# A change to a kernel

A Trainium2 kernel in raw Bass. Each change is traced through the code before it is run; then its result is given, and at the end why.

## The inputs

From the reference program:

~~~python
D_MODEL = 1024
BATCH = 1
SEQ = 1024
DEPTH = 1
SB_HEADS = 8
SB_HEAD_DIM = D_MODEL // SB_HEADS
SB_WIDTH = SB_HEADS * SB_HEAD_DIM
SB_BLOCK = 128
HG_HEADS = 8
HG_KEY_DIM = 128
HG_VAL_DIM = D_MODEL // HG_HEADS
HG_KEY_WIDTH = HG_HEADS * HG_KEY_DIM
HG_VAL_WIDTH = HG_HEADS * HG_VAL_DIM
HG_CHUNK = 64
N_BRANCHES = 2
RMS_EPS = 1e-6
IN_WIDTHS = (SB_WIDTH, SB_WIDTH, SB_WIDTH, SB_WIDTH,
             HG_KEY_WIDTH, HG_KEY_WIDTH, HG_VAL_WIDTH, HG_VAL_WIDTH,
             N_BRANCHES * D_MODEL)
IN_WIDTH = sum(IN_WIDTHS)
kernel_name = "hybrid_stickbreak_hgrn2_gated"
_drawn_inputs = setup_inputs
def setup_inputs(seed: int = 0) -> dict:
    key = jax.random.key(seed)
    ks = jax.random.split(key, 11)
    f32 = jnp.float32
    x = jax.random.normal(ks[0], (BATCH, SEQ, D_MODEL), f32)
    norm_g = 1.0 + 0.02 * jax.random.normal(ks[1], (DEPTH, D_MODEL), f32)
    w_in = jax.random.normal(ks[2], (DEPTH, D_MODEL, IN_WIDTH), f32) * D_MODEL ** -0.5
    b_gate = 0.1 * jax.random.normal(ks[3], (DEPTH, N_BRANCHES * D_MODEL), f32)
    lb_logits = 0.5 * jax.random.normal(ks[4], (DEPTH + 1, HG_HEADS, HG_KEY_DIM), f32)
    hg_norm_g = 1.0 + 0.02 * jax.random.normal(ks[5], (DEPTH, HG_HEADS, HG_VAL_DIM), f32)
    w_sb_proj = jax.random.normal(ks[6], (DEPTH, SB_WIDTH, D_MODEL), f32) * SB_WIDTH ** -0.5
    w_hg_proj = jax.random.normal(ks[7], (DEPTH, HG_VAL_WIDTH, D_MODEL), f32) * HG_VAL_WIDTH ** -0.5
    w_out = jax.random.normal(ks[8], (DEPTH, D_MODEL, D_MODEL), f32) * D_MODEL ** -0.5
    final_norm_g = 1.0 + 0.02 * jax.random.normal(ks[9], (D_MODEL,), f32)
    return {"x": x, "norm_g": norm_g, "w_in": w_in, "b_gate": b_gate, "lb_logits": lb_logits,
            "hg_norm_g": hg_norm_g, "w_sb_proj": w_sb_proj, "w_hg_proj": w_hg_proj,
            "w_out": w_out, "final_norm_g": final_norm_g}
def setup_inputs(seed=0):
    import zlib
    import numpy as np
    out = dict(_drawn_inputs(seed))
    spreads = {}
    factors = {'norm_g': 4.786,
     'b_gate': 4.224,
     'lb_logits': 3.246,
     'hg_norm_g': 8.0,
     'final_norm_g': 2.849}
    for name, (base, spread) in spreads.items():
        noise = np.random.default_rng([zlib.crc32(name.encode()), seed]).standard_normal(out[name].shape)
        drawn = base * np.exp(spread * noise) if base else spread * noise
        out[name] = __import__('jax').numpy.asarray(drawn.astype(out[name].dtype))
    for name, factor in factors.items():
        out[name] = (out[name] * factor).astype(out[name].dtype)
    return out
~~~

## The kernel

This version passes the check below. Parts that the changes do not touch are left out, as marked.

~~~python
from contextlib import ExitStack
import concourse.bass as bass
from concourse import mybir
F32 = mybir.dt.float32
F32R = mybir.dt.float32r
I32 = mybir.dt.int32
ACT = mybir.ActivationFunctionType
ALU = mybir.AluOpType
P = 128
D = 1024
S = 1024
KT = D // P
NT = S // P
HEADS = 8
HALF = S // 2
QUAD = KT // 2
# ... lines 17 to 23 left out
IDENT_MADE = 2
EARLIER_MADE = 8
CONSTANTS = EARLIER_MADE + 2 * MASKED
# ... lines 27 to 37 stand in the diff
QK_PAIR, VZ_PAIR, QF_PAIR, IZ_PAIR, GATE_PAIR = range(5)
N_HEAD_PAIRS = HEADS * len(HEAD_PAIRS)
N_GATE_PANELS = 2 * D // P
# ... lines 41 to 43 left out
PAIR_POINTS = 2 * PRODUCTS
# ... lines 45 to 58 left out
OUT_COLUMNS = (2, 3, 0, 1, 4, 5, 6, 7)
# ... lines 60 to 71 left out
def need(engine, semaphore, value):
    if isinstance(value, int) and value <= 0:
        return
# ... lines 75 to 81 stand in the diff
    with ctx:
        def sem(name):
            return ctx.enter_context(nc.semaphore(name))
        KB = 1024
        BLOCK = 4 * KB
        BASE = (nc.sbuf_base + 31) // 32 * 32
        def place(name, offset, free, dt=F32):
            return nc.alloc_sbuf_tensor_at(name, [P] + list(free), dt, offset=BASE + offset)
# ... lines 90 to 100 stand in the diff
        b_hi = place("b_hi", W + 8 * KB, [PRODUCTS, QUAD, P], F32R)
        b_lo = place("b_lo", W + 22 * KB, [PRODUCTS, QUAD, P], F32R)
        b_sum = place("b_sum", W + 22 * KB, [PRODUCTS, QUAD, P])
# ... lines 104 to 107 left out
        def block_at(i):
            return REST + i * BLOCK + (32 if i > 12 else 0) + (32 if i > 14 else 0)
        u2 = place("u2", block_at(0), [HALF])
        u3 = place("u3", block_at(0) + 2 * KB, [HALF])
        z_out = place("z_out", block_at(1), [S])
        v_tok = place("v_tok", block_at(2), [NT, P])
        k_hi = place("k_hi", block_at(3), [S], F32R)
        k_lo = place("k_lo", block_at(4), [S], F32R)
        k_raw = place("k_raw", block_at(4), [S])
        q_hi = place("q_hi", block_at(5), [S], F32R)
        q_lo = place("q_lo", block_at(6), [S], F32R)
        q_raw = place("q_raw", block_at(6), [S])
# ... lines 120 to 136 left out
        turn_in = place("turn_in", block_at(15), [S])
        scT = place("scT", block_at(16), [S])
        qk_lo = place("qk_lo", block_at(16), [S], F32R)
        at = block_at(17)
        ident = place("ident", at, [P])
# ... lines 142 to 160 stand in the diff
            return block_at(5 + 2 * e + part) if e < 6 else (2 * (e - 6) + part) * BLOCK
        def tiles(name, of, dt=F32):
# ... lines 163 to 188 left out
        banks = ctx.enter_context(nc.psum_tensor("banks", [P, 8, HALF], F32))
        pj = [banks[:, 0, :], banks[:, 1, :]]
        hb = banks[:, 4:6, :].rearrange("p a n -> p (a n)")
        turned = banks[:, 6, :]
# ... lines 193 to 199 stand in the diff
        rms_x = sem("rms_x")
        rstd_ready = sem("rstd_ready")
        xn_ready = sem("xn_ready")
# ... lines 203 to 211 stand in the diff
        w_loaded = sem("w_loaded")
        other_loaded = sem("other_loaded")
        raw_sum = sem("raw_sum")
        hi_ready = sem("hi_ready")
        w_ready = sem("w_ready")
        product_done = sem("product_done")
        block_taken = sem("block_taken")
        first_taken = sem("first_taken")
        p1_copied = sem("p1_copied")
        c12_step = sem("c12_step")
        k_hi_ready = sem("k_hi_ready")
        q_hi_ready = sem("q_hi_ready")
        qk_split = sem("qk_split")
# ... lines 225 to 297 left out
        def halfs(t, b):
            return t[:, b * HALF:(b + 1) * HALF]
        def quarter(t, i):
            return t[:, i * S // 4:(i + 1) * S // 4]
        def flat(t):
            return t[:, :, :].rearrange("p k n -> p (k n)")
        def part_of(b, s):
            return b[:, s, :, :].rearrange("p k e -> p (k e)")
# ... lines 306 to 312 stand in the diff
            return osb_in[e], 32
        def ohg_loads(e):
# ... lines 315 to 320 stand in the diff
        def out_bank(g):
            return banks[:, (g + 2) % 8, :]
# ... lines 323 to 325 left out
            return wo_hi[:, column - 4, :, :], wo_lo[:, column - 4, :, :]
        @block.sync
# ... lines 328 to 339 stand in the diff
                load_pair(4 * h + pair, [group * D + h * P for group in HEAD_PAIRS[pair]])
            def load_gate_pair(g):
                if g == 1:
                    sp.wait_ge(qk_done, 8 * HEADS)
# ... lines 344 to 347 left out
                raw, loaded, _ = gate_raw(g)
# ... lines 349 to 369 left out
            def store_gate(g, i):
                sp.wait_ge(gate_made[i], g + 1)
                sp.dma_start(gate_d[2 * g + i], gate_out[i][:, :]).then_inc(gate_stored[i], 16)
            def load_panel(t, source, first):
                if isinstance(t, int) and t < 2:
                    sp.wait_ge(raw_sum, 4 * (N_PAIRS - 1))
                else:
# ... lines 377 to 394 stand in the diff
            with sp.Fori(0, HEADS - 2) as i:
                step(i + 1, True)
                load_head_pair(i + 2, 0)
# ... lines 398 to 440 left out
        def _(pool):
# ... lines 442 to 475 left out
            pool.wait_ge(const_made, made)
            def tt(dst, a, b, op):
                return nc.gpsimd.tensor_tensor(dst, a, b, op)
            def split(n, order, s, raw):
                place_in = order.index(s) + 1
# ... lines 481 to 487 stand in the diff
                pool.wait_ge(raw_sum, 4 * n + RAW_T5)
                tt(t2[:, :, :].rearrange("p k e -> p (k e)"), raw_block(1, 1, raw), part_of(b_sum, P5), ALU.subtract).then_inc(raw_sum, 1)
            def sum_t4(n, raw=w_raw):
                pool.wait_ge(raw_sum, 4 * n + RAW_T6)
                tt(part_of(b_sum, P4), raw_block(1, 0, raw), t2[:, :, :].rearrange("p k e -> p (k e)"), ALU.subtract).then_inc(raw_sum, 1)
# ... lines 493 to 515 stand in the diff
                sum_t7(n, raw)
                split(n, SPLIT_ORDER, P7, part_of(b_sum, P7))
                freed(n, P5)
# ... lines 519 to 524 left out
                split(n, SPLIT_ORDER, P2, raw_block(1, 0, raw))
                freed(n, P3)
                split(n, SPLIT_ORDER, P3, raw_block(1, 1, raw))
# ... lines 528 to 536 stand in the diff
                pool.wait_ge(panel_hi, t + 1)
                nc.gpsimd.tensor_tensor(lo, w_raw[:, t % 2, :, :], hi.bitcast(F32), ALU.subtract).then_inc(panel_ready, 1)
            for t in range(HG_PANEL0 + KT - 1):
                if t < 2:
                    pool.wait_ge(product_done, PRODUCTS * (N_PAIRS - 1) + (P7 if t == 0 else P2) + 1)
                split_panel(t, w_hi[:, t % 2, :, :], w_lo[:, t % 2, :, :])
            for e in range(KT):
                if e == 2:
                    split_panel(LAST_HG_PANEL, w_hi[:, 1, :, :], w_lo[:, 1, :, :])
                hi, lo = out_weights(OUT_COLUMNS[e])
                split_panel(out_panel(e), hi, lo)
        @block.scalar
        def _(act):
            def copy(dst, src):
                return nc.scalar.activation(dst, src, ACT.Copy)
            act.wait_ge(const_made, IDENT_MADE)
            nc.scalar.activation(square_dump[:, 0:P], ident[:, :], ACT.Sqrt).then_inc(ss_done, 1)
            def norm_tiles(first, n):
                for i in range(first, first + n):
                    act.wait_ge(x_in[i], 16)
                    act.wait_ge(ss_done, i + 1)
                    nc.scalar.activation(square_dump[:, :], x_tok[:, i, :], ACT.Square,
                                         accum_out=rstd[:, i:i + 1]).then_inc(ss_done, 1)
                    act.wait_ge(ss_done, i + 2)
                    nc.scalar.activation(rstd[:, i:i + 1], rstd[:, i:i + 1], ACT.Sqrt, scale=1.0 / D, bias=EPS).then_inc(rms_x, 1)
            def raw_operand(s, raw=w_raw):
                return {P1: raw_block(0, 0, raw), P2: raw_block(1, 0, raw), P3: raw_block(1, 1, raw), P4: part_of(b_sum, P4),
# ... lines 564 to 607 stand in the diff
                act.wait_ge(product_done, PRODUCTS * n + 1)
                act.wait_ge(block_taken, 5 * n - 2)
                copy(u3[:, :], pair_bank(pair, P1)).then_inc(p1_copied, 1)
            def pair_point(pair, n, p, next_raw=(), last=False):
                if p == 1:
                    split(n, P4)
                    copy_p1(pair, n)
                following = {6: P1, 7: P7, 9: P6, 10: P5, 11: P2, 12: P3}
                if p in following and not last:
                    split(n + 1, following[p], *next_raw)
# ... lines 618 to 671 left out
            def high_part(h, i):
                hi, raw, made = ((qk_hi, scT, 1), (pair_hi, pair_raw, 2), (quad_hi, quad_raw, 4))[i]
# ... lines 674 to 676 left out
                nc.scalar.activation(hi[:, :], raw[:, :], ACT.Copy, scale=float(P)).then_inc(part_hi, 1)
            def first_half(h, attend):
                a = h - 1
# ... lines 680 to 688 stand in the diff
                    if u == PAIR_POINTS + 9:
                        act.wait_ge(product_done, PRODUCTS * n + P2 + 1)
                        need(act, tok_done, 4 * h)
# ... lines 692 to 701 left out
            def second_half(h):
                for u in range(POINTS):
# ... lines 704 to 731 left out
                    if u == 15:
                        act.wait_ge(block_taken, 5 * (4 * h + 2) + 5)
                        act.wait_ge(first_taken, 4 * h + 3)
                        need(act, hg_norm, h)
                        nc.scalar.activation(scT[:, :], hq[:, :], ACT.Sigmoid).then_inc(hq_sig, 1)
                    if u in FINISH_AT:
# ... lines 738 to 746 stand in the diff
                second_half(i + 1)
            def make_gate(g, i, cols, src):
                return nc.scalar.activation(gate_out[i][:, cols], src, ACT.Sigmoid, bias=bg[:, 2 * g + i:2 * g + i + 1])
            def finish_gate(g):
                act.wait_ge(block_taken, 5 * (N_HEAD_PAIRS + g) + 5)
# ... lines 752 to 857 left out
            for i in range(NT):
# ... lines 859 to 862 left out
                nc.scalar.activation(rstd[:, i:i + 1], rstd[:, i:i + 1], ACT.Sqrt, scale=1.0 / D, bias=left_ss[:, i:i + 1]).then_inc(res_rms, 1)
        @block.vector
        def _(dve):
# ... lines 866 to 873 stand in the diff
                    v.tensor_scalar(x_tok[:, i, :], x_tok[:, i, :], rstd[:, i:i + 1], None, ALU.mult).then_inc(xn_ready, 1)
            def low_part(s, k, g, made):
# ... lines 876 to 905 stand in the diff
            def take(n, taken, products, dst, bank, other):
                dve.wait_ge(product_done, PRODUCTS * n + products)
                if taken:
                    dve.wait_ge(block_taken, 5 * n + taken)
                tt(dst, bank, other, ALU.add).then_inc(block_taken, 1)
            def take_u2(pair, n):
                dve.wait_ge(p1_copied, n + 1)
                take(n, 0, P6 + 1, u2[:, :], pair_bank(pair, P6), u3[:, :])
            def take_u3(pair, n):
                take(n, 1, P7 + 1, u3[:, :], pair_bank(pair, P7), u2[:, :])
            def take_c22(pair, n, h=None):
                second = {QK_PAIR: k_raw, VZ_PAIR: z_out, QF_PAIR: forget, IZ_PAIR: z_out}
                if pair < GATE_PAIR:
                    dst = second[pair]
                else:
                    dst = gate_out[1]
                if pair == VZ_PAIR:
                    need(dve, z_stored, 32 * h)
                if pair == IZ_PAIR:
                    dve.wait_ge(z_stored, 32 * h + 16)
                take(n, 2, P5 + 1, halfs(dst, 1), pair_bank(pair if pair < GATE_PAIR else n, P5), u3[:, :])
            def take_c12(pair, n):
                dst = (k_raw, z_out, forget, z_out, gate_out[1])[pair]
                take(n, 3, P3 + 1, halfs(dst, 0), pair_bank(pair if pair < GATE_PAIR else n, P3), u2[:, :])
# ... lines 930 to 940 left out
            def k_low(h):
                dve.wait_ge(k_hi_ready, h + 1)
                tt(k_lo[:, :], k_raw[:, :], k_hi[:, :].bitcast(F32), ALU.subtract).then_inc(qk_split, 1)
            def q_low(h):
                dve.wait_ge(q_hi_ready, h + 1)
                tt(q_lo[:, :], q_raw[:, :], q_hi[:, :].bitcast(F32), ALU.subtract).then_inc(qk_split, 1)
# ... lines 947 to 1105 left out
            def second_half(h, attended_before):
# ... lines 1107 to 1128 left out
                take_c22(IZ_PAIR, n + 1, h)
                prepare_quads(h)
                low_products(h, 1)
# ... lines 1132 to 1160 stand in the diff
                first_half(i + 1, 4 * i + 4, (QK_PAIR, VZ_PAIR), True)
                second_half(i + 1, True)
            dve.wait_ge(pv_done, 8 * HEADS)
            dve.wait_ge(z_stored, 32 * HEADS)
# ... lines 1165 to 1278 left out
        def _(pe):
            mm = nc.tensor.matmul
            pe.wait_ge(const_made, IDENT_MADE)
# ... lines 1282 to 1291 stand in the diff
                return last
            def product_waits(n, s):
                if s == P1:
                    pe.wait_ge(w_ready, PRODUCTS * n + 1)
# ... lines 1296 to 1312 left out
            def project(parity, n, p):
                s = p // 2
                if p % 2 == 0:
                    product_waits(n, s)
                last = multiply(pair_bank(parity, s), s, range(2 * (p % 2), 2 * (p % 2) + 2), s <= P5)
                if p % 2 == 1:
                    last.then_inc(product_done, 1)
            def tile(t, n):
                return t[:, n * P:(n + 1) * P]
            def turn_tokens():
                for bank, first in ((attended, 0), (turned, 4)):
                    for i in range(4):
                        last = nc.tensor.transpose(tile(bank, i), tile(turn_in, first + i), ident[:, :])
                    last.then_inc(tok_done, 1)
# ... lines 1327 to 1332 stand in the diff
                bank, n_banks, m = score_banks(j)
                for c in range(n_banks):
                    for z, (q, k) in enumerate(((q_hi, k_hi), (q_hi, k_lo), (q_lo, k_hi))):
                        last = mm(banks[:, bank + c, 0:m], tile(q, j), k[:, c * m:(c + 1) * m], start=z == 0, stop=z == 2)
# ... lines 1337 to 1436 left out
            def first_half(h):
                for u in range(POINTS):
                    pair = u // PAIR_POINTS
                    project(pair, 4 * h + pair, u % PAIR_POINTS)
                    hg_pieces(h - 1, u)
            def second_half(h):
                for u in range(POINTS):
# ... lines 1444 to 1450 left out
                        attend_sb(h, PV_AT[u])
                    if u in TURN_AT and not turned_first(*TURN_AT[u]):
# ... lines 1453 to 1487 stand in the diff
                second_half(i + 1)
            for g in range(N_GATE_PAIRS):
                for p in range(PAIR_POINTS):
# ... lines 1491 to 1552 left out
~~~

## The check

Each version is built for the chip and then run in the instruction-level simulator with its race detector on. The run must end, and the outputs must be finite and agree with the reference within bounds. A version can fail by a data race, a semaphore race, a deadlock, NaN or inf, wrong values, a read of memory that it has not written, or a refusal by the build. The simulator fills memory that was never written with NaN and refuses most reads of bytes that still belong to an earlier tile.

## Change 1, to the kernel above

~~~diff
--- before.py
+++ after.py
@@ -27,11 +27,12 @@
 SB_Q, SB_K, SB_V, SB_Z, HG_Q, HG_F, HG_I, HG_Z, GATES = range(9)
 P1, P6, P7, P5, P2, P3, P4 = range(7)
 PRODUCTS = 7
-FIRST_ORDER = (P1, P2, P4, P5, P7, P6, P3)
+SECOND_ORDER = (P1, P2, P4, P7, P6, P5, P3)
 PAIR_BANKS = ((0, 1, 2, 3), (1, 0, 3, 2))
-FIRST_BANKS = {P1: 0, P2: 1, P4: 4, P5: 3, P7: 2, P6: 5, P3: 6}
+SECOND_BANKS = {P1: 4, P2: 5, P4: 6, P7: 7, P6: 2, P5: 4, P3: 3}
 SPLIT_ORDER = (P1, P7, P6, P5, P2, P3, P4)
-FIRST_SPLIT_ORDER = (P1, P2, P4, P5, P7, P6, P3)
+FIRST_BLOCKS = ((0, 0), (1, 0), (0, 1), (1, 1))
+SECOND_SPLIT_ORDER = (P1, P2, P4, P5, P7, P6, P3)
 SPLITS_BEFORE = {s: max(SPLIT_ORDER.index(t) for t in range(s + 1)) + 1 for s in range(PRODUCTS)}
 RAW_T7, RAW_T5, RAW_T6, RAW_T4 = range(1, 5)
 HEAD_PAIRS = ((SB_Q, SB_K), (SB_V, SB_Z), (HG_Q, HG_F), (HG_I, HG_Z))
@@ -75,7 +76,9 @@
     engine.wait_ge(semaphore, value)
 def products_before(n, s):
     if isinstance(n, int) and n == 0:
-        return FIRST_ORDER.index(s) + 1
+        return PRODUCTS
+    if isinstance(n, int) and n == 1:
+        return PRODUCTS + SECOND_ORDER.index(s) + 1
     return PRODUCTS * n + s + 1
 def build(nc, x, norm_g, w_in, b_gate, lb_logits, hg_norm_g, w_sb, w_hg, w_out, final_g, out):
     ctx = ExitStack()
@@ -90,11 +93,13 @@
         OPERAND = 16 * KB
         a_hi = [place(f"a_hi{s}", s * OPERAND, [QUAD, HALF], F32R) for s in range(PRODUCTS)]
         a_lo = [place(f"a_lo{s}", s * OPERAND + 8 * KB, [QUAD, HALF], F32R) for s in range(PRODUCTS)]
+        raw_a11 = place("raw_a11", P7 * OPERAND, [QUAD, HALF])
+        raw_s3 = place("raw_s3", P7 * OPERAND + 8 * KB, [QUAD, HALF])
+        raw_a21 = place("raw_a21", P5 * OPERAND, [QUAD, HALF])
         raw_s1 = place("raw_s1", P5 * OPERAND + 8 * KB, [QUAD, HALF])
-        raw_a11 = place("raw_a11", P7 * OPERAND + 8 * KB, [QUAD, HALF])
-        raw_a22 = place("raw_a22", P6 * OPERAND + 8 * KB, [QUAD, HALF])
-        raw_a12 = place("raw_a12", P3 * OPERAND + 8 * KB, [QUAD, HALF])
-        raw_a21 = place("raw_a21", P3 * OPERAND, [QUAD, HALF])
+        raw_s2 = place("raw_s2", P6 * OPERAND + 8 * KB, [QUAD, HALF])
+        a21_hi = place("a21_hi", P3 * OPERAND, [QUAD, HALF], F32R)
+        a21_lo = place("a21_lo", P3 * OPERAND + 8 * KB, [QUAD, HALF], F32R)
         W = PRODUCTS * OPERAND
         w_raw = place("w_raw", W, [2, KT, P])
         w_other = place("w_other", W + 38 * KB + 3 * BLOCK, [2, KT, P])
@@ -142,19 +147,23 @@
         mean_w = place("mean_w", at + 512, [P], F32R)
         level_mask = place("level_mask", at + 1024, [MASKED, P // 2])
         at += 1024 + MASKED * 256
-        ng = place("ng", at, [KT])
-        lb = place("lb", at + 32, [HEADS])
-        one_m_lb = place("one_m_lb", at + 64, [HEADS])
-        hgn = place("hgn", at + 96, [HEADS])
-        bg = place("bg", at + 128, [N_GATE_PANELS])
+        small = place("small", at, [6 * KT])
+        ng, lb_low, lb_high, hgn, bg = (small[:, i * KT:(i + n) * KT] for i, n in ((0, 1), (1, 1), (2, 1), (3, 1), (4, 2)))
         chunk_total = place("chunk_total", at + 192, [NT])
         left_ss = place("left_ss", at + 192, [NT])
         rstd = place("rstd", at + 224, [NT])
-        lb_in = place("lb_in", at + 256, [2, HEADS])
+        lb = place("lb", at + 256, [HEADS])
+        one_m_lb = place("one_m_lb", at + 288, [HEADS])
         earlier = place("earlier", at + 320, [P], F32R)
         ident_r = place("ident_r", at + 832, [P], F32R)
         x_tok = place("x_tok", block_at(3), [NT, D])
         earlier_raw = place("earlier_raw", block_at(11), [P])
+        small_rows = place("small_rows", block_at(11) + 512, [P])
+        b22_hi = place("b22_hi", block_at(12), [QUAD, P], F32R)
+        b22_lo = place("b22_lo", block_at(15), [QUAD, P], F32R)
+        raw_a12 = place("raw_a12", block_at(13), [QUAD, HALF])
+        raw_s4 = raw_a12
+        first_out = place("first_out", block_at(1), [4, HALF])
         square_dump = place("square_dump", block_at(16), [D])
         gate_out = [place("gate_out0", block_at(1), [S]), place("gate_out1", block_at(2), [S])]
         def own_tile(e, part):
@@ -193,7 +202,11 @@
         attended = banks[:, 7, :]
         x_in = [sem(f"x_in{i}") for i in range(NT)]
         small_in = sem("small_in")
-        ng_in = sem("ng_in")
+        small_turned = sem("small_turned")
+        small_ready = sem("small_ready")
+        first_panel = [sem("first_panel0"), sem("first_panel1")]
+        first_copied = sem("first_copied")
+        first_rows_done = sem("first_rows_done")
         const_made = sem("const_made")
         rounded = sem("rounded")
         ss_done = sem("ss_done")
@@ -203,9 +216,14 @@
         xT_done = sem("xT_done")
         a_hi_ready = sem("a_hi_ready")
         a_ready = sem("a_ready")
+        a2_hi_ready = sem("a2_hi_ready")
+        a2_ready = sem("a2_ready")
         a_raw_ready = sem("a_raw_ready")
         a_back = sem("a_back")
-        a_sum = sem("a_sum")
+        s3_made = sem("s3_made")
+        s2_made = sem("s2_made")
+        s1_made = sem("s1_made")
+        s4_made = sem("s4_made")
         s_hi_ready = sem("s_hi_ready")
         s_ready = sem("s_ready")
         lb_step = sem("lb_step")
@@ -306,7 +324,7 @@
         def raw_block(rows, panel, raw=w_raw):
             return raw[:, panel, rows * QUAD:(rows + 1) * QUAD, :].rearrange("p k e -> p (k e)")
         def gate_raw(g):
-            return (w_raw, w_loaded, 32 * (N_HEAD_PAIRS + 1 + g // 2)) if g % 2 == 0 else (w_other, other_loaded, 32 * (g // 2 + 1))
+            return (w_raw, w_loaded, 32 * (N_HEAD_PAIRS + g // 2)) if g % 2 == 0 else (w_other, other_loaded, 32 * (g // 2 + 1))
         def by_rows(w):
             return w.rearrange("(k p) e -> p k e", p=P)
         def osb_loads(e):
@@ -315,6 +333,9 @@
             return ohg_in[e % 2], 32 * (e // 2 + 1)
         def xT_bank(g):
             return banks[:, g if g < KT else 2 + (g - KT) % 6, :]
+        def first_weights(rows, panel):
+            s = {(0, 0): P7, (0, 1): P6, (1, 0): P3}.get((rows, panel))
+            return (b22_hi, b22_lo) if s is None else (b_hi[:, s, :, :], b_lo[:, s, :, :])
         def pair_bank(n, s):
             r1, r6, r7, r5 = PAIR_BANKS[n % 2]
             return banks[:, {P1: r1, P6: r6, P7: r7, P5: r5, P2: r1, P3: r5, P4: r7}[s], :]
@@ -328,12 +349,13 @@
         def _(sp):
             def load_x(i):
                 sp.dma_start(x_tok[:, i, :], x[0, i * P:(i + 1) * P, :]).then_inc(x_in[i], 16)
-            def load_small(dst, src):
-                sp.dma_start(dst, src).then_inc(small_in, 16)
+            def load_small(row, n, src):
+                sp.dma_start(small_rows[row:row + n, :], src).then_inc(small_in, 16)
             def load_pair(n, columns):
                 if isinstance(n, int) and n == 1:
                     sp.wait_ge(w_ready, PRODUCTS)
-                need(sp, raw_sum, 4 * n)
+                else:
+                    sp.wait_ge(raw_sum, 4 * n)
                 for i in range(2):
                     sp.dma_start(w_raw[:, i, :, :], by_rows(w_in[0])[:, :, bass.ds(columns[i], P)]).then_inc(w_loaded, 16)
             def load_head_pair(h, pair):
@@ -377,18 +399,18 @@
                     sp.wait_ge(panel_ready, t - 1)
                 sp.dma_start(w_raw[:, t % 2, :, :],
                              by_rows(source)[:, :, bass.ds(first, P)]).then_inc(panel_loaded[t % 2], 16)
-            for i in range(NT // 2):
+            load_x(0)
+            load_small(0, KT, norm_g[0].rearrange("(k p) -> k p", p=P))
+            load_small(KT, KT, lb_logits[0])
+            load_small(2 * KT, KT, lb_logits[1])
+            load_small(3 * KT, KT, hg_norm_g[0])
+            load_small(4 * KT, 2 * KT, b_gate[0].rearrange("(k p) -> k p", p=P))
+            for i in range(1, NT // 2):
                 load_x(i)
-            with nc.allow_non_contiguous_dma(reason="gains and biases, one value to a partition"):
-                sp.dma_start(ng[:, :], norm_g[0].rearrange("(k p) -> p k", p=P)).then_inc(ng_in, 16)
-            load_head_pair(0, 0)
+            for i in range(2):
+                sp.dma_start(w_raw[:, i, :, :], by_rows(w_in[0])[:, :, HEAD_PAIRS[0][i] * D:HEAD_PAIRS[0][i] * D + P]).then_inc(first_panel[i], 16)
             for i in range(NT // 2, NT):
                 load_x(i)
-            with nc.allow_non_contiguous_dma(reason="gains and biases, one value to a partition"):
-                load_small(lb_in[:, 0, :], lb_logits[0].rearrange("h p -> p h"))
-                load_small(lb_in[:, 1, :], lb_logits[1].rearrange("h p -> p h"))
-                load_small(hgn[:, :], hg_norm_g[0].rearrange("h p -> p h"))
-                load_small(bg[:, :], b_gate[0].rearrange("(k p) -> p k", p=P))
             step(0, False)
             load_head_pair(1, 0)
             store_z(0, 3, hz_d)
@@ -481,7 +503,7 @@
                 pool.wait_ge(hi_ready, PRODUCTS * n + place_in)
                 tt(part_of(b_lo, s), raw, part_of(b_hi, s).bitcast(F32), ALU.subtract).then_inc(w_ready, 1)
             def sum_t7(n, raw=w_raw):
-                tt(part_of(b_sum, P7), raw_block(1, 1, raw), raw_block(0, 1, raw), ALU.subtract).then_inc(raw_sum, 1)
+                tt(part_of(b_sum, P7), raw_block(0, 1, raw), raw_block(1, 1, raw), ALU.subtract).then_inc(raw_sum, 1)
             def sum_t5(n, raw=w_raw):
                 tt(part_of(b_sum, P5), raw_block(0, 1, raw), raw_block(0, 0, raw), ALU.subtract).then_inc(raw_sum, 1)
             def sum_t6(n, raw=w_raw):
@@ -493,23 +515,34 @@
             def freed(n, s):
                 pool.wait_ge(product_done, products_before(n - 1, s))
             t2_flat = t2[:, :, :].rearrange("p k e -> p (k e)")
-            pool.wait_ge(w_loaded, 32)
-            split(0, FIRST_SPLIT_ORDER, P1, raw_block(0, 0))
-            split(0, FIRST_SPLIT_ORDER, P2, raw_block(1, 0))
-            sum_t7(0)
-            sum_t5(0)
-            sum_t6(0)
-            sum_t4(0)
-            split(0, FIRST_SPLIT_ORDER, P4, part_of(b_sum, P4))
-            split(0, FIRST_SPLIT_ORDER, P5, part_of(b_sum, P5))
+            for i, (rows, panel) in enumerate(FIRST_BLOCKS):
+                pool.wait_ge(hi_ready, i + 1)
+                hi, lo = first_weights(rows, panel)
+                tt(lo.rearrange("p k e -> p (k e)"), raw_block(rows, panel), hi.rearrange("p k e -> p (k e)").bitcast(F32),
+                   ALU.subtract).then_inc(w_ready, 1 if i < 3 else 4)
             for i, (dst, s) in enumerate(((raw_a11, P1), (raw_a12, P2))):
                 pool.wait_ge(a_ready, QUAD * (i + 1))
                 tt(flat(dst), flat(a_hi[s]).bitcast(F32), flat(a_lo[s]).bitcast(F32), ALU.add).then_inc(a_back, 1)
-            split(0, FIRST_SPLIT_ORDER, P7, part_of(b_sum, P7))
-            split(0, FIRST_SPLIT_ORDER, P6, t2_flat)
-            split(0, FIRST_SPLIT_ORDER, P3, raw_block(1, 1))
+            def second_split(s, raw):
+                split(1, SECOND_SPLIT_ORDER, s, raw)
+            pool.wait_ge(w_loaded, 32)
+            second_split(P1, raw_block(0, 0))
+            second_split(P2, raw_block(1, 0))
+            tt(part_of(b_sum, P5), raw_block(0, 1), raw_block(0, 0), ALU.subtract).then_inc(raw_sum, 5)
+            pool.wait_ge(raw_sum, 5)
+            tt(t2_flat, raw_block(1, 1), part_of(b_sum, P5), ALU.subtract).then_inc(raw_sum, 1)
+            pool.wait_ge(raw_sum, 6)
+            tt(part_of(b_sum, P4), raw_block(1, 0), t2_flat, ALU.subtract).then_inc(raw_sum, 1)
+            second_split(P4, part_of(b_sum, P4))
+            second_split(P5, part_of(b_sum, P5))
+            pool.wait_ge(first_rows_done, 1)
+            tt(part_of(b_sum, P7), raw_block(0, 1), raw_block(1, 1), ALU.subtract).then_inc(raw_sum, 1)
+            second_split(P7, part_of(b_sum, P7))
+            second_split(P6, t2_flat)
+            pool.wait_ge(product_done, PRODUCTS)
+            second_split(P3, raw_block(1, 1))
             def prepare(n, raw=w_raw, loaded=w_loaded, count=None):
-                pool.wait_ge(loaded, 32 * n + 32 if count is None else count)
+                pool.wait_ge(loaded, 32 * n if count is None else count)
                 freed(n, P1)
                 split(n, SPLIT_ORDER, P1, raw_block(0, 0, raw))
                 freed(n, P7)
@@ -528,9 +561,9 @@
                 freed(n, P4)
                 sum_t4(n, raw)
                 split(n, SPLIT_ORDER, P4, part_of(b_sum, P4))
-            prepare(1)
-            with pool.Fori(0, N_HEAD_PAIRS - 2) as i:
-                prepare(i + 2)
+            prepare(2)
+            with pool.Fori(0, N_HEAD_PAIRS - 3) as i:
+                prepare(i + 3)
             for g in range(N_GATE_PAIRS):
                 prepare(N_HEAD_PAIRS + g, *gate_raw(g))
             def split_panel(t, hi, lo):
@@ -564,44 +597,91 @@
                         P5: part_of(b_sum, P5), P6: t2[:, :, :].rearrange("p k e -> p (k e)"), P7: part_of(b_sum, P7)}[s]
             def made_by(s):
                 return {P4: RAW_T4, P5: RAW_T5, P6: RAW_T6, P7: RAW_T7}.get(s, 0)
-            def split_first(s):
-                act.wait_ge(w_loaded, 32)
-                need(act, raw_sum, made_by(s))
+            def split_first(i):
+                rows, panel = FIRST_BLOCKS[i]
+                act.wait_ge(first_panel[panel], 16)
+                copy(first_weights(rows, panel)[0].rearrange("p k e -> p (k e)"), raw_block(rows, panel)).then_inc(hi_ready, 1 if i < 3 else 4)
+            def split_second(s):
+                if s in (P1, P2, P3):
+                    act.wait_ge(w_loaded, 32)
+                else:
+                    act.wait_ge(raw_sum, {P5: 5, P6: 6, P4: 7, P7: 8}[s])
+                if s in (P7, P6):
+                    act.wait_ge(first_rows_done, 1)
+                if s == P3:
+                    act.wait_ge(product_done, PRODUCTS)
                 copy(part_of(b_hi, s), raw_operand(s)).then_inc(hi_ready, 1)
             def split(n, s, raw=w_raw, loaded=w_loaded, count=None):
                 if made_by(s):
                     act.wait_ge(raw_sum, 4 * n + made_by(s))
                 else:
-                    act.wait_ge(loaded, 32 * n + 32 if count is None else count)
+                    act.wait_ge(loaded, 32 * n if count is None else count)
                 act.wait_ge(product_done, products_before(n - 1, s))
                 copy(part_of(b_hi, s), raw_operand(s, raw)).then_inc(hi_ready, 1)
+            def first_high(k):
+                act.wait_ge(xT_done, k + 1)
+                nc.scalar.activation(a_hi[P1 if k < QUAD else P2][:, k % QUAD, :], xT_bank(k), ACT.Copy,
+                                     scale=ng[:, k:k + 1]).then_inc(a_hi_ready, 1)
+            def second_high(k):
+                act.wait_ge(xT_done, KT + k + 1)
+                hi = a21_hi if k < QUAD else a_hi[P4]
+                nc.scalar.activation(hi[:, k % QUAD, :], xT_bank(KT + k), ACT.Copy, scale=ng[:, k:k + 1]).then_inc(a2_hi_ready, 1)
+            def take_first(i, done):
+                act.wait_ge(product_done, done)
+                copy(first_out[:, i, :], banks[:, i % 2 if i in (0, 3) else 1 - i % 2, :]).then_inc(first_copied, 1)
+            def sum_high(s, raw, made):
+                act.wait_ge(made, QUAD if s != P3 else 1)
+                if s == P3:
+                    act.wait_ge(product_done, PRODUCTS)
+                copy(flat(a_hi[s]), flat(raw)).then_inc(s_hi_ready, 1)
             norm_tiles(0, 4)
+            split_first(0)
+            split_first(1)
+            act.wait_ge(small_ready, 1)
+            for k in range(4):
+                first_high(k)
+            split_first(2)
+            split_first(3)
+            norm_tiles(4, 1)
+            first_high(4)
+            first_high(5)
+            norm_tiles(5, 1)
+            first_high(6)
+            first_high(7)
+            norm_tiles(6, 2)
             act.wait_ge(const_made, EARLIER_MADE)
             copy(earlier[:, :], earlier_raw[:, :]).then_inc(rounded, 1)
             copy(ident_r[:, :], ident[:, :]).then_inc(rounded, 1)
-            split_first(P1)
-            split_first(P2)
-            act.wait_ge(ng_in, 16)
-            for k in range(KT):
-                act.wait_ge(xT_done, k + 1)
-                nc.scalar.activation(a_hi[P1 if k < QUAD else P2][:, k % QUAD, :], xT_bank(k), ACT.Copy,
-                                     scale=ng[:, k:k + 1]).then_inc(a_hi_ready, 1)
-            norm_tiles(4, 4)
-            for s in FIRST_SPLIT_ORDER[2:]:
-                split_first(s)
+            split_second(P1)
+            split_second(P2)
+            take_first(0, 1)
+            for k in range(QUAD):
+                second_high(k)
+                nc.scalar.activation(raw_a21[:, k, :], xT_bank(KT + k), ACT.Copy, scale=ng[:, k:k + 1]).then_inc(a_raw_ready, 1)
+                if k == 2:
+                    take_first(2, 2)
+            split_second(P4)
+            split_second(P5)
+            for k in range(QUAD, KT):
+                second_high(k)
+            sum_high(P7, raw_s3, s3_made)
+            split_second(P7)
+            split_second(P6)
+            sum_high(P6, raw_s2, s2_made)
+            sum_high(P5, raw_s1, s1_made)
+            take_first(1, 3)
+            take_first(3, PRODUCTS)
+            split_second(P3)
+            act.wait_ge(product_done, products_before(1, P1))
+            copy(u3[:, :], banks[:, SECOND_BANKS[P1], :]).then_inc(p1_copied, 2)
+            sum_high(P3, raw_s4, s4_made)
+            act.wait_ge(xT_done, 2 * KT)
+            copy(k_hi[:, :], first_out[:, 2:4, :].rearrange("p a n -> p (a n)")).then_inc(k_hi_ready, 1)
+            copy(q_hi[:, :], first_out[:, 0:2, :].rearrange("p a n -> p (a n)")).then_inc(q_hi_ready, 1)
             act.wait_ge(lb_step, 1)
-            nc.scalar.activation(lb[:, :], lb_in[:, 0, :], ACT.Sigmoid).then_inc(lb_step, 1)
-            for k in range(KT):
-                g = KT + k
-                act.wait_ge(xT_done, g + 1)
-                raw = raw_a21 if k < QUAD else raw_a22
-                nc.scalar.activation(raw[:, k % QUAD, :], xT_bank(g), ACT.Copy, scale=ng[:, k:k + 1]).then_inc(a_raw_ready, 1)
-                if k >= QUAD:
-                    nc.scalar.activation(a_hi[P4][:, k % QUAD, :], xT_bank(g), ACT.Copy,
-                                         scale=ng[:, k:k + 1]).then_inc(a_hi_ready, 1)
-            for s, raw, sums in ((P5, raw_s1, 1), (P7, raw_a11, 2), (P6, raw_a22, 3), (P3, raw_a12, 4)):
-                act.wait_ge(a_sum, sums if s != P3 else 4)
-                copy(flat(a_hi[s]), flat(raw)).then_inc(s_hi_ready, 1)
+            nc.scalar.activation(lb[:, :], lb_low, ACT.Sigmoid).then_inc(lb_step, 1)
+            for t in SPLIT_ORDER[:-1]:
+                split(2, t)
             def take_c11(n, dst):
                 copy(halfs(dst, 0), pair_bank(n, P1)).then_inc(first_taken, 1)
             def copy_p1(pair, n):
@@ -680,9 +760,8 @@
                 for u in range(POINTS):
                     pair, p = u // PAIR_POINTS, u % PAIR_POINTS
                     n = 4 * h + pair
-                    if not (isinstance(h, int) and h == 0 and pair == 0 and p == 1):
-                        pair_point(pair, n, p)
-                    if u == 9 and (not isinstance(h, int) or h > 0):
+                    pair_point(pair, n, p)
+                    if u == 9:
                         act.wait_ge(product_done, PRODUCTS * n + P2 + 1)
                         need(act, sb_stored, 16 * h)
                         take_c11(pair, q_raw)
@@ -738,9 +817,6 @@
                         finish_sb(h, FINISH_AT[u])
                     if u in HIGH_AT:
                         high_part(h, HIGH_AT[u])
-            act.wait_ge(product_done, 1)
-            copy(u3[:, :], banks[:, FIRST_BANKS[P1], :]).then_inc(p1_copied, 1)
-            first_half(0, False)
             second_half(0)
             with act.Fori(0, HEADS - 1) as i:
                 first_half(i + 1, True)
@@ -866,8 +942,8 @@
             v = nc.vector
             def tt(dst, a, b, op):
                 return v.tensor_tensor(dst, a, b, op)
-            def scale_x(first):
-                for i in range(first, first + 4):
+            def scale_x(first, n):
+                for i in range(first, first + n):
                     dve.wait_ge(rms_x, i + 1)
                     v.reciprocal(rstd[:, i:i + 1], rstd[:, i:i + 1]).then_inc(rstd_ready, 1)
                     dve.wait_ge(rstd_ready, i + 1)
@@ -876,30 +952,56 @@
                 dve.wait_ge(a_hi_ready, made)
                 v.scalar_tensor_tensor(out=a_lo[s][:, k % QUAD, :], in0=xT_bank(g), scalar=ng[:, k:k + 1],
                                        in1=a_hi[s][:, k % QUAD, :].bitcast(F32), op0=ALU.mult, op1=ALU.subtract).then_inc(a_ready, 1)
-            scale_x(0)
-            for k in range(KT):
-                low_part(P1 if k < QUAD else P2, k, k, k + 1)
-            dve.wait_ge(small_in, 16 * 4)
-            tt(lb_in[:, 0, :], lb_in[:, 0, :], lb_in[:, 1, :], ALU.subtract).then_inc(lb_step, 1)
-            scale_x(4)
-            for k in range(QUAD, KT):
-                low_part(P4, k, KT + k, KT + k - QUAD + 1)
+            def second_low(k):
+                dve.wait_ge(a2_hi_ready, k + 1)
+                hi, lo = (a21_hi, a21_lo) if k < QUAD else (a_hi[P4], a_lo[P4])
+                v.scalar_tensor_tensor(out=lo[:, k % QUAD, :], in0=xT_bank(KT + k), scalar=ng[:, k:k + 1],
+                                       in1=hi[:, k % QUAD, :].bitcast(F32), op0=ALU.mult, op1=ALU.subtract).then_inc(a2_ready, 1)
+            def from_bank(dst, k, other, op):
+                return v.scalar_tensor_tensor(out=dst[:, k % QUAD, :], in0=xT_bank(KT + k), scalar=ng[:, k:k + 1],
+                                              in1=other[:, k % QUAD, :], op0=ALU.mult, op1=op)
+            def make_s3(k):
+                dve.wait_ge(a_back, 1)
+                from_bank(raw_s3, k, raw_a11, ALU.subtract).then_inc(s3_made, 1)
             def low_sum(s, raw, made):
                 dve.wait_ge(s_hi_ready, made)
                 tt(flat(a_lo[s]), flat(raw), flat(a_hi[s]).bitcast(F32), ALU.subtract).then_inc(s_ready, 1)
-            dve.wait_ge(a_raw_ready, KT)
-            tt(flat(raw_s1), flat(raw_a21), flat(raw_a22), ALU.add).then_inc(a_sum, 1)
-            dve.wait_ge(a_back, 1)
-            tt(flat(raw_a11), flat(raw_a11), flat(raw_a21), ALU.subtract).then_inc(a_sum, 1)
-            low_sum(P5, raw_s1, 1)
-            dve.wait_ge(a_sum, 2)
-            tt(flat(raw_a22), flat(raw_a22), flat(raw_a11), ALU.subtract).then_inc(a_sum, 1)
-            dve.wait_ge(a_sum, 3)
+            dve.wait_ge(small_turned, 1)
+            v.tensor_copy(small[:, :], xT_bank(KT - 1)[:, 0:6 * KT]).then_inc(small_ready, 1)
+            scale_x(0, 4)
+            for k in range(KT):
+                low_part(P1 if k < QUAD else P2, k, k, k + 1)
+                if k in (3, 5):
+                    scale_x(4 + (k - 3) // 2, 1)
+            scale_x(6, 2)
+            dve.wait_ge(small_ready, 1)
+            tt(lb_low, lb_low, lb_high, ALU.subtract).then_inc(lb_step, 1)
+            second_low(0)
+            make_s3(0)
+            second_low(1)
+            make_s3(1)
+            for k in range(2, QUAD):
+                second_low(k)
+            second_low(QUAD)
+            second_low(QUAD + 1)
+            make_s3(2)
+            make_s3(3)
+            second_low(QUAD + 2)
+            second_low(QUAD + 3)
+            for k in range(QUAD, KT):
+                dve.wait_ge(s3_made, k - QUAD + 1)
+                from_bank(raw_s2, k, raw_s3, ALU.add).then_inc(s2_made, 1)
+            for k in range(QUAD, KT):
+                dve.wait_ge(a_raw_ready, k - QUAD + 1)
+                from_bank(raw_s1, k, raw_a21, ALU.add).then_inc(s1_made, 1)
+            low_sum(P7, raw_s3, 1)
+            dve.wait_ge(s2_made, QUAD)
             dve.wait_ge(a_back, 2)
-            tt(flat(raw_a12), flat(raw_a12), flat(raw_a22), ALU.subtract).then_inc(a_sum, 1)
-            low_sum(P7, raw_a11, 2)
-            low_sum(P6, raw_a22, 3)
-            low_sum(P3, raw_a12, 4)
+            tt(flat(raw_s4), flat(raw_a12), flat(raw_s2), ALU.subtract).then_inc(s4_made, 1)
+            dve.wait_ge(s4_made, 1)
+            low_sum(P6, raw_s2, 2)
+            low_sum(P5, raw_s1, 3)
+            low_sum(P3, raw_s4, 4)
             dve.wait_ge(lb_step, 2)
             v.tensor_scalar(one_m_lb[:, :], lb[:, :], -1.0, 1.0, ALU.mult, ALU.add).then_inc(lb_step, 1)
             dve.wait_ge(lb_step, 3)
@@ -1132,29 +1234,30 @@
                 low_products(h, 2)
                 take_c12(IZ_PAIR, n + 1)
                 take_c21(IZ_PAIR, n + 1, h)
-            def first_bank(s):
-                return banks[:, FIRST_BANKS[s], :]
-            dve.wait_ge(p1_copied, 1)
-            dve.wait_ge(product_done, 2)
-            tt(halfs(q_raw, 0), first_bank(P2), u3[:, :], ALU.add).then_inc(first_taken, 1)
-            dve.wait_ge(product_done, FIRST_ORDER.index(P6) + 1)
-            tt(u2[:, :], first_bank(P6), u3[:, :], ALU.add).then_inc(block_taken, 1)
-            dve.wait_ge(block_taken, 1)
-            tt(u3[:, :], first_bank(P7), u2[:, :], ALU.add).then_inc(block_taken, 1)
-            dve.wait_ge(block_taken, 2)
-            tt(halfs(k_raw, 1), first_bank(P5), u3[:, :], ALU.add).then_inc(block_taken, 1)
-            tt(u2[:, :], first_bank(P5), u2[:, :], ALU.add).then_inc(c12_step, 1)
+            def second_bank(s):
+                return banks[:, SECOND_BANKS[s], :]
+            def second_done(s):
+                dve.wait_ge(product_done, products_before(1, s))
+            dve.wait_ge(p1_copied, 2)
+            second_done(P2)
+            tt(halfs(turn_in, 0), second_bank(P2), u3[:, :], ALU.add).then_inc(first_taken, 2)
+            dve.wait_ge(k_hi_ready, 1)
+            tt(k_lo[:, :], first_out[:, 2:4, :].rearrange("p a n -> p (a n)"), k_hi[:, :].bitcast(F32), ALU.subtract).then_inc(qk_split, 1)
+            dve.wait_ge(q_hi_ready, 1)
+            tt(q_lo[:, :], first_out[:, 0:2, :].rearrange("p a n -> p (a n)"), q_hi[:, :].bitcast(F32), ALU.subtract).then_inc(qk_split, 1)
+            second_done(P6)
+            tt(u2[:, :], second_bank(P6), u3[:, :], ALU.add).then_inc(block_taken, 6)
+            dve.wait_ge(block_taken, 6)
+            tt(u3[:, :], second_bank(P7), u2[:, :], ALU.add).then_inc(block_taken, 1)
+            dve.wait_ge(block_taken, 7)
+            second_done(P5)
+            dve.wait_ge(qk_split, 2)
+            tt(halfs(z_out, 1), second_bank(P5), u3[:, :], ALU.add).then_inc(block_taken, 1)
+            tt(u2[:, :], second_bank(P5), u2[:, :], ALU.add).then_inc(c12_step, 1)
             dve.wait_ge(c12_step, 1)
-            dve.wait_ge(product_done, PRODUCTS)
-            tt(halfs(k_raw, 0), first_bank(P3), u2[:, :], ALU.add).then_inc(block_taken, 1)
-            tt(halfs(q_raw, 1), first_bank(P4), u3[:, :], ALU.add).then_inc(block_taken, 1)
-            k_low(0)
-            q_low(0)
-            take_u2(VZ_PAIR, 1)
-            take_u3(VZ_PAIR, 1)
-            take_c22(VZ_PAIR, 1, 0)
-            take_c12(VZ_PAIR, 1)
-            take_c21(VZ_PAIR, 1, 0)
+            second_done(P3)
+            tt(halfs(z_out, 0), second_bank(P3), u2[:, :], ALU.add).then_inc(block_taken, 1)
+            tt(halfs(turn_in, 1), second_bank(P4), u3[:, :], ALU.add).then_inc(block_taken, 1)
             dve.wait_ge(const_made, CONSTANTS)
             second_half(0, False)
             with dve.Fori(0, HEADS - 1) as i:
@@ -1282,10 +1385,8 @@
             def turn_x(tile, k):
                 return nc.tensor.transpose(xT_bank(KT * (tile // 4) + k)[:, tile % 4 * P:(tile % 4 + 1) * P],
                                            x_tok[:, tile, k * P:(k + 1) * P], ident[:, :])
-            def multiply(bank, s, ks, opens, h_ready=None):
+            def multiply(bank, s, ks, opens):
                 for k in ks:
-                    if h_ready is not None:
-                        pe.wait_ge(a_ready, h_ready + k + 1)
                     for z, (w, t) in enumerate(((b_hi, a_hi), (b_hi, a_lo), (b_lo, a_hi))):
                         last = mm(bank, w[:, s, k, :], t[s][:, k, :], start=opens and k == 0 and z == 0,
                                   stop=k == QUAD - 1 and z == 2, skip_group_check=not opens)
@@ -1327,6 +1428,8 @@
             def scores(h, j):
                 if j == 0:
                     pe.wait_ge(qk_split, 2 * h + 2)
+                    if isinstance(h, int) and h == 0:
+                        pe.wait_ge(c12_step, 1)
                     need(pe, on_done, 2 * h)
                 elif j > 1:
                     pe.wait_ge(sig_done, 8 * h + (j - 1 if j < 4 else j))
@@ -1453,35 +1556,78 @@
                         turn(h, *TURN_AT[u])
                     if u in QK_AT:
                         scores(h, QK_AT[u])
+            pe.wait_ge(small_in, 16 * 5)
+            nc.tensor.transpose(xT_bank(KT - 1)[:, 0:6 * KT], small_rows[0:6 * KT, :], ident[0:6 * KT, 0:6 * KT]).then_inc(small_turned, 1)
             for i in range(4):
                 pe.wait_ge(xn_ready, i + 1)
                 for k in range(KT):
+                    if i == 0 and k == KT - 1:
+                        pe.wait_ge(small_ready, 1)
                     last = turn_x(i, k)
                     if i == 3:
                         last.then_inc(xT_done, 1)
-            def first_product(s):
-                pe.wait_ge(w_ready, FIRST_SPLIT_ORDER.index(s) + 1)
-                if s in (P5, P7, P6, P3):
-                    pe.wait_ge(s_ready, {P5: 1, P7: 2, P6: 3, P3: 4}[s])
-                multiply(banks[:, FIRST_BANKS[s], :], s, range(QUAD), True,
-                         {P1: 0, P2: QUAD, P4: KT}.get(s)).then_inc(product_done, 1)
-            pe.wait_ge(a_ready, QUAD)
-            first_product(P1)
-            first_product(P2)
-            pe.wait_ge(xn_ready, NT)
-            for k in range(KT):
-                need(pe, a_raw_ready, k - 5)
+            def first_block(rows, panel, k, closes=True):
+                tokens, bank = rows, banks[:, panel, :]
+                hi, lo = first_weights(k // QUAD, panel)
+                if tokens == 0:
+                    h_hi, h_lo = a_hi[P1 if k < QUAD else P2], a_lo[P1 if k < QUAD else P2]
+                else:
+                    h_hi, h_lo = (a21_hi, a21_lo) if k < QUAD else (a_hi[P4], a_lo[P4])
+                for z, (w, t) in enumerate(((hi, h_hi), (hi, h_lo), (lo, h_hi))):
+                    last = mm(bank, w[:, k % QUAD, :], t[:, k % QUAD, :], start=k == 0 and z == 0, stop=k == KT - 1 and z == 2,
+                              skip_group_check=True)
+                return last
+            def turn_second(k):
                 for i in range(4, NT):
                     last = turn_x(i, k)
                 last.then_inc(xT_done, 1)
-            for s in FIRST_ORDER[2:]:
-                first_product(s)
+            for k in range(KT):
+                pe.wait_ge(a_ready, k + 1)
+                if k % QUAD == 0:
+                    pe.wait_ge(w_ready, k // QUAD + 1)
+                last = first_block(0, 0, k)
+            last.then_inc(product_done, 1)
+            for k in range(KT):
+                if k % QUAD == 0:
+                    pe.wait_ge(w_ready, (3, 7)[k // QUAD])
+                if k == QUAD:
+                    pe.wait_ge(xn_ready, NT)
+                    for t in range(6):
+                        turn_second(t)
+                last = first_block(0, 1, k)
+            last.then_inc(product_done, 1)
+            for k in range(KT):
+                pe.wait_ge(a2_ready, k + 1)
+                if k == 0:
+                    pe.wait_ge(first_copied, 1)
+                last = first_block(1, 0, k)
+                if k == KT - 1:
+                    last.then_inc(product_done, 1)
+                if k == 0:
+                    pe.wait_ge(first_copied, 2)
+                last = first_block(1, 1, k)
+                if k == QUAD - 1:
+                    last.then_inc(first_rows_done, 1)
+                if k in (1, 2):
+                    pe.wait_ge(s3_made, k)
+                    pe.wait_ge(a_raw_ready, k)
+                    turn_second(5 + k)
+            last.then_inc(product_done, 4)
+            def second_product(s):
+                pe.wait_ge(w_ready, PRODUCTS + SECOND_SPLIT_ORDER.index(s) + 1)
+                if s in (P7, P6, P5, P3):
+                    pe.wait_ge(s_ready, {P7: 1, P6: 2, P5: 3, P3: 4}[s])
+                if s == P1:
+                    pe.wait_ge(s3_made, QUAD)
+                if s == P4:
+                    pe.wait_ge(s1_made, QUAD)
+                if s == P5:
+                    pe.wait_ge(p1_copied, 2)
+                multiply(banks[:, SECOND_BANKS[s], :], s, range(QUAD), True).then_inc(product_done, 1)
+            for s in SECOND_ORDER:
+                second_product(s)
             pe.wait_ge(const_made, CONSTANTS)
             pe.wait_ge(rounded, 2)
-            pe.wait_ge(first_taken, 1)
-            pe.wait_ge(block_taken, 1)
-            for p in range(PAIR_POINTS):
-                project(1, 1, p)
             second_half(0)
             with pe.Fori(0, HEADS - 1) as i:
                 first_half(i + 1)
~~~

### Trace

1. Hunks in order.
- Constants: `SECOND_ORDER`, `SECOND_BANKS`, `FIRST_BLOCKS` and `SECOND_SPLIT_ORDER` replace the FIRST tables. `products_before` gets cases n = 0 and n = 1.
- Placement: `raw_a11`, `raw_s3`, `raw_a21`, `raw_s2`, `a21_hi/lo` in operand slots; `small`, `small_rows`, `b22_hi/lo`, `raw_a12`, `first_out` in blocks.
- New semaphores; `gate_raw` count down by 32; `first_weights`.
- Sync: small loads by rows, `first_panel`, `load_pair` waits changed, `load_head_pair(0, 0)` removed.
- Pool: direct splits for pair 0, Strassen-type splits for pair 1, sign of `sum_t7`, `prepare` from 2.
- Scalar, vector and tensor: pair 0 as plain blocks, pair 1 as seven products, head 0's `first_half` removed; `scores` gets a `c12_step` wait.

2. Algebra. `sum_t7` becomes b12 − b22 for every pair. `make_s3` gives bank·ng − `raw_a11` = a21 − a11. Both factors change sign, so the product stands. `raw_s2` = a22 + s3 and `raw_s4` = a12 − s2, the usual forms. No value fault here.

3. Small inputs. Five DMAs into `small_rows` fill 8+8+8+8+16 = 48 rows; PE waits `small_in` 80, transposes 48 rows into bank 7, and DVE copies to `small` and increments `small_ready`. Does `turn_x(0, 7)` overwrite bank 7 early? It is preceded by `pe.wait_ge(small_ready, 1)`. ACT waits `small_ready` before using `ng`. `small` is 192 bytes, ending where `chunk_total` begins. Legal and written first.

4. Pair 0 counts. `hi_ready` steps 1,1,1,4 = 7; `w_ready` the same, 7. PE waits 1, 2, 3, 7 for the four blocks in `FIRST_BLOCKS` order, matching. `product_done` is 1, 2, 3, then 7. `first_copied` 1 (bank 0) and 2 (bank 1) gate reuse at k = 0 of the second token half. `take_first` reads bank 0 for i = 0, 1 and bank 1 for i = 2, 3, so q is `first_out[0:2]` and k is `[2:4]`.

5. Transpose banks of the second half: g = 8..15 give banks 2,3,4,5,6,7,2,3. Can `turn_second(6)` overwrite bank 2 under a reader? At k = 1 PE has waited `a2_ready` 2, `s3_made` 1 and `a_raw_ready` 1, which cover all four readers of g = 8. At k = 2 the counts are 3, 2, 2, covering bank 3. Closed.

6. Pair 1 banks. P1 in bank 4 waits `s3_made` 4; the remaining ACT read of g = 10, 11 precedes `second_high(7)`, covered through `a2_ready` 8. P4 in bank 6 and the later banks 7, 2, 3 come after `s1_made` 4. P5 reuses bank 4 after `p1_copied` 2. No conflict found.

7. Deadlock check. ACT's `norm_tiles(4, 1)` precedes DVE's need of `rms_x` 5 after `low_part` k = 3; the 6th tile likewise follows `first_high(5)`. `second_high(6)` needs `xT_done` 15, given at k = 1, which needs `s3_made` 1 from before `second_low(2)`. `split_second(P4)` needs `raw_sum` 7, whose pool chain needs only P1, P2 splits and `w_loaded` 32. `first_rows_done` needs `a2_ready` 4, and second_low(0..3) precede the P4 split. No cycle in the printed lines.

8. Operand slots. `sum_high(P7)` overwrites `raw_a11` after `s3_made` 4; `sum_high(P5)` overwrites `raw_a21` after `s1_made` 4; `sum_high(P3)` overwrites `a21_hi` after `product_done` 7. Weight slots P7, P6 are reused after `first_rows_done`, P3 after `product_done` 7. `b_sum` shares bytes with `b_lo`, and the P7 sum is written after `first_rows_done`. All ordered.

9. `w_raw` reuse by sync. Pair 1: `if n == 1: sp.wait_ge(w_ready, PRODUCTS)`; w_ready 7 means all four pair-0 blocks are read. Closed for pair 1. Pair 2: `sp.wait_ge(raw_sum, 4 * n)` = 8. Who brings `raw_sum` to 8, and is every read of pair 1's `w_raw` over by then? Pool: T5 adds 5, T6 makes 6, T4 makes 7, T7 makes 8. After T7 the pool still runs `second_split(P7, ...)`, `second_split(P6, t2_flat)`, then `pool.wait_ge(product_done, PRODUCTS)` and `second_split(P3, raw_block(1, 1))`, which reads `w_raw[:, 1, 4:8, :]`. ACT's `split_second(P3)` reads the same block after `product_done` 7.

10. Is this different from the ordinary pair? In `prepare(n)` the splits of P2 and P3 come before `sum_t4`, the last increment, so 4(n+1) does imply that the raw blocks have been read. For pair 1 the order is `SECOND_SPLIT_ORDER`, with P3 last, and the count 8 comes two splits earlier. The version before had the same out-of-order splits for pair 0 and, for load 1, waited `w_ready` PRODUCTS, the count of the finished P3 split. That wait remains on n == 1; the out-of-order pair is now 1, whose overwriting load is n == 2, and that load has no wait for `w_ready` 14.

11. Times. T7 can run once `first_rows_done` is 1, after k = 3 of the (1, ·) blocks. `product_done` 7 comes four k later: 4 × 6 = 24 matmuls of 512 columns. The two 512 KiB loads of pair 2 may start at `raw_sum` 8, so panel 1 can land before or during ACT's P3 copy. Even where it happens to land later, no semaphore joins the two accesses.

12. Can another line hold sync back? `step` is in omitted lines. Printed lines show `load_head_pair(1, 0)` issued before `store_z(0, 3, hz_d)`, that is, a load ahead of the store of the preceding pair's result, so a covering store wait between loads 1 and 2 is not indicated. The printed guard meant for this is `load_pair`'s own, and it falls short. Same-queue order would not help, since the readers are on ACT and Pool.

13. Remaining counts: `block_taken` 6+1+1+1+1 = 10 = 5·2, `first_taken` 2, `p1_copied` 2, `qk_split` 2, `raw_sum` 8, `w_loaded` 32n. All agree with pair 2's generic waits. `z_out` over `first_out` is written after `qk_split` 2.

14. Weighing: everything else checked closes; the pair-2 DMA into `w_raw` against the P3 reads of `raw_block(1, 1)` is unordered in the printed code. A race detector would meet it before any wrong value is compared. The forecast is a data race.

Verdict before the run: it fails with a data race (chance of passing: 13 in 100).

### Result

The version failed with a data race.

~~~text
PsumBankConflict: PSUM bank conflict (core 0): DVE READ(banks) and the earlier Activation READ(banks) both use PSUM bank 2, partitions 0-31, and nothing orders them: the earlier instruction is Activation instruction #36 and engine DVE is only synchronized with Activation instructions through #35.
Prior Instruction I-1041 : ACT Activation out=[dt.float32@raw_a21_65_set:[[2048, 128], [1, 512]]] in=[dt.float32@banks_set+1024:[[4096, 128], [1, 512]], 0, dt.float32@small_113_set:[[48, 128], [1, 1]], 0] func=ActivationFunctionType.Copy  update:S[a_raw_ready]++1
Current Instruction I-2294 : DVE TensorScalarPtr wait:S[a2_hi_ready]>=1 out=[dt.float32r@a21_lo_69_set:[[2048, 128], [1, 512]]] in=[dt.float32@banks_set+1024:[[4096, 128], [1, 512]], dt.float32@small_113_set:[[48, 128], [1, 1]], dt.float32@a21_hi_68_set:[[2048, 128], [1, 512]]] op0=AluOpType.mult reverse0=False op1=AluOpType.subtract reverse1=False apply_transpose=False is_tensor_scalar_addr=False is_scalar_tensor_tensor=True is_tensor_tensor_scan=False negate_second_output=False  update:S[a2_ready]++1
~~~

## Trying a fix

The message names bank 2 at g = 8. Activation #36, the `raw_a21` copy, and DVE's `second_low(0)` both read it. `second_high(k)` increments `a2_hi_ready` before that copy, so `a2_hi_ready` 1 orders DVE only through #35. The change moved the high copy ahead of the raw copy; banks 3, 4 and 5 have the same slip. DVE must also wait for `a_raw_ready` k + 1 while k < QUAD. A wait in `second_low` also covers `make_s3` behind it and leaves ACT's order alone. A second unordered pair is the one of steps 9 and 10: pair 2's load waits `raw_sum` 8, while the P3 splits still read `w_raw`. That load needs `w_ready` 14, the last split of pair 1.

~~~diff
--- before.py
+++ after.py
@@ -353,6 +353,6 @@
                 sp.dma_start(small_rows[row:row + n, :], src).then_inc(small_in, 16)
             def load_pair(n, columns):
-                if isinstance(n, int) and n == 1:
-                    sp.wait_ge(w_ready, PRODUCTS)
+                if isinstance(n, int) and n in (1, 2):
+                    sp.wait_ge(w_ready, PRODUCTS * n)
                 else:
                     sp.wait_ge(raw_sum, 4 * n)
@@ -955,4 +955,6 @@
             def second_low(k):
                 dve.wait_ge(a2_hi_ready, k + 1)
+                if k < QUAD:
+                    dve.wait_ge(a_raw_ready, k + 1)
                 hi, lo = (a21_hi, a21_lo) if k < QUAD else (a_hi[P4], a_lo[P4])
                 v.scalar_tensor_tensor(out=lo[:, k % QUAD, :], in0=xT_bank(KT + k), scalar=ng[:, k:k + 1],
~~~

Each raw copy directly follows its high copy, and the one wait between two raw copies, `product_done` 2, needs no `second_low`, so the DVE wait closes no cycle. `w_ready` 14 follows T7 and both P3 reads, and implies `raw_sum` 8; its chain needs only pair 1's load. No space changes. The remaining risk is a bank or block reuse in left-out lines of `second_half(0)`, which the first fault may have hidden. A pass is more likely than not. Chance of passing: 70 in 100.

The patched version failed with a data race.

~~~text
RaceCondition: Single-core race (core 0)
WRITE(a_lo2_58) without proper synchronization with prior op READ(raw_s3_64) which is DVE instruction #39, but this WRITE is only synchronized with DVE instructions through #36.
Prior Instruction I-2322 : DVE TensorScalarPtr wait:S[s3_made]>=1 out=[dt.float32@raw_s2_67_set:[[2048, 128], [1, 512]]] in=[dt.float32@banks_set+3072:[[4096, 128], [1, 512]], dt.float32@small_113_set+4:[[48, 128], [1, 1]], dt.float32@raw_s3_64_set:[[2048, 128], [1, 512]]] op0=AluOpType.mult reverse0=False op1=AluOpType.add reverse1=False apply_transpose=False is_tensor_scalar_addr=False is_scalar_tensor_tensor=True is_tensor_tensor_scan=False negate_second_output=False  update:S[s2_made]++1
[cut]
~~~

### A second try, on top of the first

The bank 2 conflict is gone, and a fault that it hid shows; the rest of the message is cut. DVE #39 makes `raw_s2` for k = 4 from `raw_s3`. `low_sum(P7, raw_s3, 1)` then writes `a_lo[P7]`, the same bytes, knowing DVE only through #36, the fourth `make_s3`, by way of `s_hi_ready` 1. The wait for `s2_made` QUAD stands one line too late; moved up, it covers all four readers. The same slip on ACT: the copy to `k_hi` reads `first_out` without waiting for its own `first_copied` 4. A neighbouring slip: `copy_p1` for pair 2 waits `block_taken` 8 before writing `u3`, but the change's last add for pair 1 reads `u3` at count 10, so ACT needs that count first.

~~~diff
--- before.py
+++ after.py
@@ -677,4 +677,5 @@
             sum_high(P3, raw_s4, s4_made)
             act.wait_ge(xT_done, 2 * KT)
+            act.wait_ge(first_copied, 4)
             copy(k_hi[:, :], first_out[:, 2:4, :].rearrange("p a n -> p (a n)")).then_inc(k_hi_ready, 1)
             copy(q_hi[:, :], first_out[:, 0:2, :].rearrange("p a n -> p (a n)")).then_inc(q_hi_ready, 1)
@@ -818,4 +819,5 @@
                     if u in HIGH_AT:
                         high_part(h, HIGH_AT[u])
+            act.wait_ge(block_taken, 10)
             second_half(0)
             with act.Fori(0, HEADS - 1) as i:
@@ -997,6 +999,6 @@
                 dve.wait_ge(a_raw_ready, k - QUAD + 1)
                 from_bank(raw_s1, k, raw_a21, ALU.add).then_inc(s1_made, 1)
+            dve.wait_ge(s2_made, QUAD)
             low_sum(P7, raw_s3, 1)
-            dve.wait_ge(s2_made, QUAD)
             dve.wait_ge(a_back, 2)
             tt(flat(raw_s4), flat(raw_a12), flat(raw_s2), ALU.subtract).then_inc(s4_made, 1)
~~~

`s2_made` 4 and `first_copied` 4 come from instructions earlier on the waiting engine, so neither can deadlock. `block_taken` 10 needs pair 1's products and copies that ACT issues before `second_half(0)`, and no count from ACT after it. No counts or places change. The other same-engine reuses in the printed prologue have covering waits. What remains is a hand-over into left-out lines of `second_half(0)`; a pass is somewhat more likely than not. Chance of passing: 66 in 100.

The patched version passed the check.

The pass confirms moving `s2_made` up, and with the first try cures both reported faults. The patched version was not run on a chip. The waits for `w_ready` 14, `first_copied` 4 and `block_taken` 10 were not tested alone. The last may be more order than needed: "ACT needs that count first" is unproven, since left-out `product_waits` may supply it. It holds all of ACT's work in `second_half(0)` until DVE's tenth count. "The change moved the high copy" is inexact: for k < QUAD no high copy existed before. "the one wait between two raw copies" omits `xT_done`. "its chain needs only pair 1's load" is too narrow: the P3 splits also wait for `product_done` 7, whose loads sync has issued earlier, so no cycle follows.

## Why change 1 failed

The Trainium skill's PSUM page gives the deciding rule: two engines on one bank × quadrant collide, reads against reads included. Before the change only ACT read the transposed blocks of g = 8 to 11, so there was no DVE read of them to order. The page measured mostly wrong data for colliding reads; a chip is harmed if these overlap, which is likely, since the raw copy stands directly behind the high copy that releases DVE.

The second run's rule, as the check applies it: DVE's program order does not put a DVE write after an earlier DVE instruction's read of the same bytes; here the write over `raw_s3` needs a wait reaching that reader.

The trace in hindsight. The outcome was reached by a wrong cause: the `w_raw` load concerns other accesses, and the run reported the reads of bank 2. Step 6's "No conflict found" is too wide: its checks of pair 1's product writes hold, but two reading engines meet unordered in banks 2 to 5. Step 5 counted the four readers of bank 2 only against PE's next write, never against each other. Its counts recompute. Step 7's "second_low(0..3) precede the P4 split" should name ACT's `second_high(0..3)`: no printed line orders DVE's `second_low` before that split, though no cycle follows from it. Its "only P1, P2 splits and `w_loaded` 32" also leaves out Pool's earlier waits for pair 0's `hi_ready` and for `a_ready` 8, which close no cycle either.

Step 8's "All ordered" is false, as the second run shows: it followed ACT's write over `raw_a11`, but not DVE's write over `raw_s3` after `raw_s2` reads it. Step 4 found the right halves of `first_out` without asking what orders ACT's later read of them after ACT's own writes.

In steps 9 and 10 the printed lines show that `raw_sum` 8 does not wait for the P3 reads, and the patched version waits for `w_ready` 14 instead. No run reported that race. Step 11's "no semaphore joins the two accesses" and step 12 rest on the left-out `step`, which may hold another wait, so that race is not proven. Step 13's totals add up, but a matching total does not show that `u3` is free: `copy_p1` for pair 2 waits for 8, and the last read of `u3` comes with count 10. Step 14's "everything else checked closes" is false, since both reported faults lie among the things checked.

To carry over. When a change makes two engines read one PSUM bank in the same quadrant, pair every reader on one engine with every reader on the other, and check that a wait, direct or through a chain, orders each pair. A count raised by an earlier instruction of the first engine does not cover its later read. Where bytes are reused, ask the same of readers on the writing engine itself.
